# A change to a kernel

A Trainium2 kernel in Tile. Each change is traced through the code before it is run; then its result is given, and at the end why.

## The inputs

From the reference program:

~~~python
D_MODEL = 1024
BATCH = 1
SEQ = 256
DEPTH = 2
N_MIXERS = 2
SB_HEADS = 16
SB_HEAD_DIM = D_MODEL // SB_HEADS
Q_BLOCK = 128
D_RNN = (D_MODEL * 5) // 4
LRU_BLOCKS = 10
LRU_BLOCK_W = D_RNN // LRU_BLOCKS
CONV_W = 4
LRU_C = 8.0
D_FF = ((8 * D_MODEL // 3 + 127) // 128) * 128
N_SUB = 3
MACARON_W = 0.5
EPS = 1e-6
N_SB_LAYERS = (DEPTH + 1) // 2
N_LRU_LAYERS = DEPTH // 2
kernel_name = "hybrid_stickbreak_rglru_macaron_adaln"
_drawn_inputs = setup_inputs
def setup_inputs(seed: int = 0) -> dict:
    key = jax.random.key(seed)
    ks = jax.random.split(key, 24)
    D = D_MODEL
    f32 = jnp.float32
    nrm = lambda k, shape, s: jax.random.normal(k, shape, f32) * s
    x = nrm(ks[0], (BATCH, SEQ, D), 1.0)
    c = nrm(ks[1], (BATCH, D), 1.0)
    mod_w = nrm(ks[2], (DEPTH, D, N_SUB * 3 * D), 0.2 * D ** -0.5)
    mod_b = nrm(ks[3], (DEPTH, N_SUB * 3 * D), 0.05)
    norm_g = 1.0 + nrm(ks[4], (DEPTH, N_SUB, D), 0.02)
    ffn_w_gu = nrm(ks[5], (DEPTH, 2, D, 2 * D_FF), D ** -0.5)
    ffn_w_down = nrm(ks[6], (DEPTH, 2, D_FF, D), D_FF ** -0.5)
    sb_w_qkv = nrm(ks[7], (N_SB_LAYERS, D, 3 * D), D ** -0.5)
    sb_w_o = nrm(ks[8], (N_SB_LAYERS, D, D), D ** -0.5)
    lru_w_in = nrm(ks[9], (N_LRU_LAYERS, D, 2 * D_RNN), D ** -0.5)
    lru_conv_w = nrm(ks[10], (N_LRU_LAYERS, CONV_W, D_RNN), CONV_W ** -0.5)
    lru_conv_b = nrm(ks[11], (N_LRU_LAYERS, D_RNN), 0.02)
    lru_w_r = nrm(ks[12], (N_LRU_LAYERS, LRU_BLOCKS, LRU_BLOCK_W, LRU_BLOCK_W), LRU_BLOCK_W ** -0.5)
    lru_b_r = nrm(ks[13], (N_LRU_LAYERS, D_RNN), 0.1)
    lru_w_i = nrm(ks[14], (N_LRU_LAYERS, LRU_BLOCKS, LRU_BLOCK_W, LRU_BLOCK_W), LRU_BLOCK_W ** -0.5)
    lru_b_i = nrm(ks[15], (N_LRU_LAYERS, D_RNN), 0.1)
    a_c = jax.random.uniform(ks[16], (N_LRU_LAYERS, D_RNN), f32, 0.9, 0.999)
    a0 = a_c ** (1.0 / LRU_C)
    lru_lambda = jnp.log(a0) - jnp.log1p(-a0)
    lru_w_out = nrm(ks[17], (N_LRU_LAYERS, D_RNN, D), D_RNN ** -0.5)
    final_norm_g = 1.0 + nrm(ks[18], (D,), 0.02)
    return {"x": x, "c": c, "mod_w": mod_w, "mod_b": mod_b, "norm_g": norm_g,
            "ffn_w_gu": ffn_w_gu, "ffn_w_down": ffn_w_down,
            "sb_w_qkv": sb_w_qkv, "sb_w_o": sb_w_o,
            "lru_w_in": lru_w_in, "lru_conv_w": lru_conv_w, "lru_conv_b": lru_conv_b,
            "lru_w_r": lru_w_r, "lru_b_r": lru_b_r, "lru_w_i": lru_w_i, "lru_b_i": lru_b_i,
            "lru_lambda": lru_lambda, "lru_w_out": lru_w_out, "final_norm_g": final_norm_g}
def setup_inputs(seed=0):
    import zlib
    import numpy as np
    out = dict(_drawn_inputs(seed))
    spreads = {}
    factors = {'lru_b_r': 8.0, 'lru_b_i': 3.405, 'final_norm_g': 2.909}
    for name, (base, spread) in spreads.items():
        noise = np.random.default_rng([zlib.crc32(name.encode()), seed]).standard_normal(out[name].shape)
        drawn = base * np.exp(spread * noise) if base else spread * noise
        out[name] = __import__('jax').numpy.asarray(drawn.astype(out[name].dtype))
    for name, factor in factors.items():
        out[name] = (out[name] * factor).astype(out[name].dtype)
    return out
~~~

## The kernel

This version passes the check below. Parts that the changes do not touch are left out, as marked.

~~~python
from contextlib import ExitStack
import concourse.bass as bass
import concourse.tile as tile
from concourse import mybir
from concourse._compat import with_exitstack
F32 = mybir.dt.float32
F32R = mybir.dt.float32r
BF16 = mybir.dt.bfloat16
AF = mybir.ActivationFunctionType
ALU = mybir.AluOpType
PSUM = bass.MemoryType.PSUM
P = 128
T = 256
TX = T + 2
D = 1024
KD = D // P
DFF = 2816
NF = DFF // P
DR = 1280
NR = DR // P
NB = NR // 2
S = 384
EPS = 1e-6
NEG = -1e30
LRU_C = 8.0
MAC = 0.5
CH = 2048
HALF = 1024
SQ = 8
NFIRST = 2
LAT0, RATE0, RATE = 950.0, 390.0, 360.0
SMALL = (0, 7)
EARLY, MID, LATE = 4, 4, 18
KICK0, PLAIN = (1, 3, 5, 7), 4
HXPAD, HKPAD, ARPAD = 112, 16, 56
SKIP = 1
KICKS = (2, 3, 7, 9, 11, 15, 19)
OFF_NG = 0
OFF_MB = OFF_NG + 6 * KD
OFF_FG = OFF_MB + 2 * 9 * KD
OFF_CW = OFF_FG + KD
OFF_CB = OFF_CW + 4 * NR
OFF_BR = OFF_CB + NR
OFF_BI = OFF_BR + NR
OFF_LAM = OFF_BI + NR
NPAR = OFF_LAM + NR
NP0 = OFF_MB + 3 * KD
TABLES = {
    "silu": "silu_and_others",
# ... lines 50 to 52 left out
    "exp": "exp_and_others",
    "gelu": "gelu_apprx_tanh_and_others",
}
TABLE_NS = 1283.0
CELL = P
LOOK, MARGIN = 6, 500.0
class Space:
    def __init__(self, name, cells, view, prev=()):
        self.name, self.cells, self.view, self.prev = name, cells, view, prev
        self.queue, self.head, self.live = [], 0, 0
        self.exclusive = False
        self.last = 0.0
        self.free = [0.0] * cells
    def fit(self, n):
        best = None
        for a in range(self.cells - n + 1):
            part = self.free[a : a + n]
            if None in part:
                continue
            t = max(part)
            if best is None or t < best[0]:
                best = (t, a)
        return best
    def drained(self):
        return self.head == len(self.queue) and self.live == 0
class Buf:
    def __init__(self, space=None, n=1, ap=None, name=""):
        self.space, self.n, self.fixed, self.name = space, n, ap, name
        self.at, self.uses, self.hist, self.all, self.users = None, 0, {}, [], []
    def __call__(self):
        return self.fixed if self.fixed is not None else self.space.view(self.at, self.n)
class Op:
    __slots__ = ("eng", "cost", "fn", "deps", "succ", "left", "ready", "allocs", "bufs", "table", "prio", "nominal",
                 "start", "end", "seq", "soft", "lat")
LAT = {"PE": 230.0, "ACT": 210.0, "DVE": 170.0, "DMA": 3500.0, "POOL": 200.0}
START = {"PE": 1170.0, "DVE": 2840.0, "ACT": 1960.0, "DMA": 2300.0}
SAME = {"PE": 0.0, "ACT": 140.0, "DVE": 60.0, "DMA": 0.0, "POOL": 100.0}
class Program:
    def __init__(self):
        self.ops, self.loads = [], {}
        self.pe = 0.0
    def op(self, eng, cost, fn, r=(), w=(), after=(), table=None, lat=None):
        o = Op()
        o.eng, o.cost, o.fn, o.table, o.lat = eng, cost, fn, table, lat
        o.deps, o.succ, o.allocs, o.seq = {}, [], [], len(self.ops)
        o.nominal = self.pe if eng == "PE" else None
        if eng == "PE":
            self.pe += cost
            self.last_pe = o
        bufs = set()
        for acc, write in ((r, False), (w, True)):
            for b in acc:
                b, part = b if isinstance(b, tuple) else (b, None)
                bufs.add(b)
                if write and b.space is not None and not b.hist:
                    o.allocs.append(b)
                    b.space.queue.append(b)
                parts = list(b.hist) if part is None else [part, None]
                for q in parts:
                    h = b.hist.get(q)
                    if h is None:
                        continue
                    if h[0] is not None:
                        o.deps[h[0]] = True
                    if write:
                        for x in h[1]:
                            o.deps.setdefault(x, False)
                if write:
                    if part is None:
                        b.hist = {None: [o, []]}
                    else:
                        b.hist[part] = [o, []]
                else:
                    b.hist.setdefault(part, [None, []])[1].append(o)
        for x in after:
            o.deps.setdefault(x, False)
        o.deps.pop(o, None)
        for b in bufs:
            b.uses += 1
            b.users.append(o)
            if b.space is not None and b.space.exclusive:
                for x in b.all:
                    if x.eng != eng:
                        o.deps[x] = True
                b.all.append(o)
        o.bufs = bufs
        self.ops.append(o)
        return o
    @staticmethod
    def lag(a, b, data):
        if a.eng == b.eng:
            return SAME[a.eng] if data else 0.0
        return (a.lat or LAT[a.eng]) if data else 100.0
    def schedule(self):
# ... lines 147 to 153 left out
        for sp in spaces:
# ... lines 155 to 182 left out
        table = None
# ... lines 184 to 317 left out
        return sorted(order, key=lambda o: o.start)
def c_act(n, psum=False, ptr=0):
    return (51.0 if psum else 93.0) + 0.8333 * n + 93.0 * ptr
def c_dve(n):
    return 68.0 + 1.042 * n
def c_mm(n, passes=3):
    return (432.0 if passes == 4 else 114.0 * passes) * max(n, 256) / 256
def c_dma(n, rate=RATE):
    return n * P * 4 / rate + 20.0
@with_exitstack
def trunk(ctx, tc, xT, cb, par, modw, gu0, gu, wdn, qk, wv, wo, win, wri, wout, out):
    nc = tc.nc
    act, dve, pe, pool, sp = nc.scalar, nc.vector, nc.tensor, nc.gpsimd, nc.sync
    ctx.enter_context(tc.manual_schedule())
    pr = Program()
    const = ctx.enter_context(tc.tile_pool(name="const", bufs=1))
    psum = ctx.enter_context(tc.tile_pool(name="ps", bufs=1, space=PSUM))
    def f32(ap):
        return ap.bitcast(F32)
    def ring(name, n, cols, dt=F32, pl=const, pitch=0):
        if pitch:
            whole = pl.tile([P, n * pitch], dt, tag=name, name=name)
            tiles = [whole[:, i * pitch : i * pitch + cols] for i in range(n)]
        else:
            tiles = [pl.tile([P, cols], dt, tag=f"{name}{i}", name=f"{name}{i}") for i in range(n)]
        return Space(name, n, lambda at, _: tiles[at]), tiles
# ... lines 344 to 349 left out
    const.tile([P, HXPAD], F32, tag="pad0", name="pad0")
    hxr, _ = ring("hx", 20, TX, F32R, pitch=320)
    const.tile([P, HKPAD], F32, tag="pad2", name="pad2")
# ... lines 353 to 362 left out
    xbr, xbt = ring("xb", 2, T + 4)
    phase = {"tiles": None, "stack": None, "now": -1}
    phases = []
    def new_phase(r_cells, f_cells, dts=(F32R, F32)):
        k = len(phases)
        prev = phases[-1]["spaces"] if phases else ()
        ph = {"size": (r_cells, f_cells), "dts": dts}
        def view(which):
            def v(at, n):
                enter(k)
                return phase["tiles"][which][:, at * CELL : (at + n) * CELL]
            return v
        ph["spaces"] = tuple(
            Space(f"ph{k}{n}", c, view(i), prev) for i, (n, c) in enumerate((("r", r_cells), ("f", f_cells))))
        phases.append(ph)
        return ph["spaces"]
    def enter(k):
        if phase["now"] == k:
            return
        assert phase["now"] == k - 1
        if phase["stack"] is not None:
            phase["stack"].close()
        st = ExitStack()
        pl = st.enter_context(tc.tile_pool(name=f"ph{k}", bufs=1, reuse_waits="tile"))
        tiles = []
        for n, c, dt in zip("rf", phases[k]["size"], phases[k]["dts"]):
            tiles.append(pl.tile([P, c * CELL], dt, name=f"arena{n}{k}") if c else None)
        phase.update(tiles=tiles, stack=st, now=k)
    def fixed(name, cols, dt=F32):
        return const.tile([P, cols], dt, tag=name, name=name)
# ... lines 393 to 395 left out
    pars = Buf(ap=fixed("pars", NPAR))
# ... lines 397 to 424 left out
    psp = Buf(ap=fixed("psp", NR))
    def col(off, n=1):
        return pars()[:, off : off + n]
    for l in range(2):
# ... lines 429 to 432 left out
    gbias = Buf(ap=fixed("gbias", KD))
    fixed("pad1", ARPAD)
    def dma(dst, src, n, w, after=(), lat=None, rate=RATE):
        return pr.op("DMA", c_dma(n, rate), lambda: sp.dma_start(dst(), src), w=w, after=after, lat=lat)
    def act_dma(dst, src, r, w, lat=2600.0):
        return pr.op("ACT", 60.0, lambda: act.dma_start(dst(), src), r, w, lat=lat)
    def A(o, i, f, n, r, w, table=None, psum=False, ptr=0, after=(), **kw):
        def fn():
            act.activation(o(), i(), f, **{k: (v() if callable(v) else v) for k, v in kw.items()})
        return pr.op("ACT", c_act(n, psum, ptr), fn, r, w, after, table)
    def V(fn, n, r, w, cost=None, ptr=0):
        return pr.op("DVE", cost or c_dve(n) + 62.0 * ptr, fn, r, w)
    def load(src, n, name, chain=None, size=HALF, plain=0):
        raw = Buf(rawr, name=f"raw_{name}")
        part = None
        if chain is None:
            dma(lambda: raw()[:, :n], src, n, [raw])
        res = []
        for a in range(0, n, size):
            m = min(n - a, size)
            if chain is not None:
                part = a
                chain(lambda a=a, m=m: raw()[:, a : a + m], src[:, a : a + m], m, [(raw, a)])
            if len(res) < plain:
                res.append((raw, part))
                continue
            h, lo = Buf(whr, name=f"wh_{name}"), Buf(wlr, name=f"wl_{name}")
            def fh(h=h, a=a, m=m):
                act.activation(h()[:, :m], raw()[:, a : a + m], AF.Copy)
            def fl(h=h, lo=lo, a=a, m=m):
                dve.tensor_tensor(lo()[:, :m], raw()[:, a : a + m], f32(h()[:, :m]), ALU.subtract)
            pr.op("ACT", c_act(m), fh, [(raw, part)], [h])
            V(fl, m, [(raw, part), h], [lo])
            res.append((h, lo))
        return res
    class Acc:
        def __init__(self, name):
            self.b = Buf(banks, name=name)
            self.started = False
        def group(self, part, o, w, wc, xs, xc, stop, parts=(None,), passes=(0, 1, 2)):
# ... lines 473 to 476 left out
            xh, xl = xs
            def fn():
                seq = ((wh, xh), (wh, xl), (wl, xh))
                for n, i in enumerate(passes):
                    u, v = seq[i]
                    pe.matmul(o(b()), wc(u()), xc(v()), start=start and n == 0, stop=stop and n == len(passes) - 1,
                              skip_group_check=True)
# ... lines 484 to 490 left out
    def group32(acc, part, o, w, wc, x32, xc, n, stop):
        b = acc.b
        start = not acc.started
        acc.started = True
        pr.op("PE", c_mm(n, 4), lambda: pe.matmul(o(b()), wc(w()), xc(x32()), start=start, stop=stop, skip_group_check=True),
              [w, x32] + ([] if start else [(b, "start")]), [(b, part)] + ([(b, "start")] if start else []))
    def group(acc, part, o, w, wc, xs, xc, n, stop, parts=(None,)):
        xs_n[0] = n
        return acc.group(part, o, w, wc, xs, xc, stop, parts)
    def mod_tile(l, s, w, t, after=(), lat=None, rate=RATE, home=None):
        m = mraw[l, s, w]
        raw = home or Buf(modr)
        load_ = dma(raw, modw[l, (s * 3 + w) * KD + t], D, [raw], after, lat, rate)
        def fn():
            dve.scalar_tensor_tensor(raw(), raw(), 1.0, cact(), ALU.mult, ALU.mult, accum_out=m()[:, t : t + 1])
        V(fn, D, [raw, cact], [raw, (m, t)])
        return load_
# ... lines 508 to 510 left out
        rr = [(m, t) for t in range(t0, t0 + n)]
# ... lines 512 to 526 left out
    def add_square(gen, d):
        if d == 0:
            q = ssq[gen] = Buf(ssqr)
            A(q, x[d], AF.Square, T, [x[d]], [q])
            return
        q = Buf(sqr)
        A(q, x[d], AF.Square, T, [x[d]], [q])
        a = ssq[gen]
        if gen == "end" and d >= KD - 2:
            ssq[gen] = (a if isinstance(a, tuple) else (a,)) + (q,)
        else:
            V(lambda: dve.tensor_tensor(a(), a(), q(), ALU.add), T, [q, a], [a])
# ... lines 539 to 549 left out
        A(o, r, AF.Exp, T, [r], [o], table="lnexp", scale=-0.5)
        return o
    def scaled(gen, d):
        gs, sh = mfin[gen + (1,)], mfin[gen + (0,)]
        hi, lo = Buf(hxr), Buf(hxr)
        gcur.setdefault(gen, []).append((hi, lo))
        c = slice(d, d + 1)
        shc = lambda: sh()[:, c].to_broadcast([P, 2])
        A(lambda: hi()[:, T:], shc, AF.Copy, 2, [(sh, d)], [(hi, 1)])
        V(lambda: dve.tensor_tensor(lo()[:, T:], shc(), f32(hi()[:, T:]), ALU.subtract), 2, [(sh, d), (hi, 1)], [(lo, 1)])
        A(lambda: hi()[:, :T], x[d], AF.Copy, T, [x[d], (gs, d)], [(hi, 0)], ptr=1, scale=lambda: gs()[:, c])
        V(lambda: dve.scalar_tensor_tensor(lo()[:, :T], x[d](), gs()[:, c], f32(hi()[:, :T]), ALU.mult, ALU.subtract), T,
          [x[d], (gs, d), (hi, 0)], [(lo, 0)], ptr=1)
    def norm_chunk(gen, d, q, whole=False):
        gs, sh = mfin[gen + (1,)], mfin[gen + (0,)]
        hp, hi, lo = Buf(hpr), Buf(hxr), Buf(hxr)
# ... lines 566 to 576 left out
    def norm(gen, q):
        for d in range(KD):
            norm_chunk(gen, d, q)
        other_copy(gen)
    def other_copy(gen, after=()):
        hi, lo = hcur[gen][0]
        h2, l2 = hkick[gen] = Buf(hkr), Buf(hkr)
        A(h2, lambda: f32(hi()[:, :T]), AF.Copy, T, [hi], [h2], after=after)
        V(lambda: dve.tensor_copy(l2(), f32(lo()[:, :T])), T, [lo, h2], [l2])
    def down(l, s, nxt, srcs, ys, nlast, hook=None, post=None, n32=0, kicks=(0,)):
        accs = [Acc(f"acc_{l}_{s}_{i}") for i in range(5)]
        place = [(accs[d // 2], d % 2) for d in range(7)] + [(accs[4], 0)]
        gate = mfin[l, s, 2]
        n = len(srcs)
        ws = []
        def step(d, k):
            acc, j = place[d]
            y, yc = ys(k)
            o = lambda b: b[:, j * T : (j + 1) * T]
            if k < 2 * n32:
                c0 = (k % 2) * D + d * P
                group32(acc, j, o, ws[k], lambda u: u[:, c0 : c0 + P], y, lambda v: v[:, yc], T, False)
            else:
                group(acc, j, o, ws[k], lambda u: u[:, d * P : (d + 1) * P], y, lambda v: v[:, yc], T, k == 2 * n - 1)
        def residual(d):
            acc, j = place[d]
            def fn():
                dve.scalar_tensor_tensor(x[d](), acc.b()[:, j * T : (j + 1) * T], gate()[:, d : d + 1], x[d](), ALU.mult,
                                         ALU.add)
            V(fn, T, [(acc.b, j), (gate, d), x[d]], [x[d]], ptr=1)
            add_square(nxt, d)
            if nxt != "end":
                scaled(nxt, d)
            else:
                A(x[d], x[d], AF.Copy, T, [x[d], pars], [x[d]], ptr=1, scale=lambda: col(OFF_FG + d))
        for c in range(n):
            if c < n32:
                raw = Buf(rawr)
                dma(raw, srcs[c], CH, [raw])
                ws += [raw, raw]
            else:
                ws += load(srcs[c], CH, f"dn_{l}_{s}_{c}")
            if hook is not None and c < n - nlast - SKIP:
                hook(c)
            if c < n - nlast:
                for d in range(KD):
                    for k in (2 * c, 2 * c + 1):
                        step(d, k)
                        if d == 0 and k == 2 * c and c in kicks:
                            kick_op(*place[d])
            if post is not None:
                post(c)
        for ds in ((0, 1), (2, 3), (4, 5), (6,), (7,)):
            for d in ds:
                for k in range(2 * (n - nlast), 2 * n):
                    step(d, k)
            for d in ds:
                residual(d)
    def up(acc, ws, gen, kick=False):
        for k in range(KD):
            for g in range(2):
                c0 = (k % 4) * 256 + g * P
                h = hkick[gen] if kick and k == 0 and gen in hkick else hcur[gen][k]
                group(acc, (g, 0), lambda b, g=g: b[:, g * T : (g + 1) * T], ws[k // 4],
                      lambda u, c0=c0: u[:, c0 : c0 + P], h, lambda v: v[:, :T], T, k == KD - 1)
    def kick_op(acc, j, key=None):
        b = acc.b
        pr.op("PE", 130.0, lambda: pe.matmul(b()[:, j * T : j * T + 64], zero[:, :P], ident[:, :64], start=False, stop=False,
                                             skip_group_check=True), [(b, "start")], [(b, j if key is None else key)])
    def up_first(gen, ws, scale=(1.0, 1.0)):
        gx = gcur.pop(gen)
        accs = {}
        for i, w in enumerate(ws):
# ... lines 650 to 652 left out
            for k in range(KD):
                for g in range(2):
                    c0 = (k % 4) * 256 + g * P
                    group(accs[i][g], 0, lambda b: b[:, :TX], w[k // 4], lambda u, c0=c0: u[:, c0 : c0 + P], gx[k],
                          lambda v: v, TX, k == KD - 1, parts=(0, 1))
        def evict(i, g):
            b, t, c = accs[i][g].b, Buf(tr), Buf(bcr)
            V(lambda: dve.tensor_scalar(c()[:, :1], b()[:, T : T + 1], scale[g], None, ALU.mult), 1, [b], [c])
            V(lambda: dve.scalar_tensor_tensor(t(), b()[:, :T], scale[g], q(), ALU.mult, ALU.mult), T, [b, q], [t])
            return t, c, lambda: c()[:, :1]
# ... lines 663 to 665 left out
    def swiglu_tile(acc, y):
        b = acc.b
        sg, a = Buf(sgr), Buf(ar)
        A(sg, lambda: b()[:, :T], AF.Silu, T, [(b, (0, 0))], [sg], table="silu", psum=True)
        V(lambda: dve.tensor_tensor(a(), b()[:, T:], sg(), ALU.mult), T, [(b, (1, 0)), sg], [a])
        split(y, a, T)
    def split(y, a, n):
        A(y[0], a, AF.Copy, n, [a], [y[0]])
        V(lambda: dve.tensor_tensor(y[1](), a(), f32(y[0]()), ALU.subtract), n, [a, y[0]], [y[1]])
    def ffn(l, s, nxt, hook):
# ... lines 676 to 678 left out
        else:
            R, _ = new_phase(2 * NF * 2, 0)
        ys = []
        def tile_out():
            ys.append((Buf(R, 2), Buf(R, 2)))
            return ys[-1]
        if j == 0:
# ... lines 686 to 690 left out
            def early(k, w):
                if k == KD:
                    return
                last[:] = [mod_tile(0, 0, w, k, last, LAT0, RATE0, Buf(rows, 8))]
                m, f = mraw[0, 0, w], mfin[0, 0, w]
                mk, fk = (lambda: m()[:, k : k + 1]), (lambda: f()[:, k : k + 1])
                if w == 1:
                    A(fk, mk, AF.Identity, 1, [(m, k), (pars, 0), gb], [(f, k)], ptr=2, scale=lambda: col(goff + k),
                      bias=lambda: gb()[:, k : k + 1])
                else:
                    A(fk, mk, AF.Identity, 1, [(m, k), (pars, 0)], [(f, k)], ptr=1, bias=lambda: col(boff + k))
            def plain_group(acc, g, raw, part, c0):
                b, start = acc.b, g == 0
                acc.started = True
                pr.op("PE", c_mm(T, 4), lambda: pe.matmul(b()[:, g * T : (g + 1) * T], raw()[:, c0 : c0 + P], h0(),
                                                          start=start, stop=False, skip_group_check=True),
                      [(raw, part), h0] + ([] if start else [(b, "start")]),
                      [(b, (g, 0))] + ([(b, "start")] if start else []))
            xq, xq_parts = Buf(F, 14, name="xq"), (range(1, 2), range(2, 4), range(4, KD))
            def normed(ks):
                d0, n = ks[0], len(ks)
                V(lambda: dve.tensor_tensor(
                    (xq()[:, (d0 - 1) * T : (d0 - 1 + n) * T]).rearrange("p (d t) -> p d t", d=n),
                    xall[:, d0 * T : (d0 + n) * T].rearrange("p (d t) -> p d t", d=n),
                    q().unsqueeze(1).to_broadcast([P, n, T]), ALU.mult), n * T, [x[d] for d in ks] + [q], [(xq, d0)])
            def first_chunk(k):
                part = [ks[0] for ks in xq_parts if k in ks][0]
                gs, sh = mfin[0, 0, 1], mfin[0, 0, 0]
                hp, hi, lo = Buf(hpr), Buf(hxr), Buf(hxr)
                hcur.setdefault((0, 0), []).append((hi, lo))
                xk = lambda: (xq()[:, (k - 1) * T : k * T])
                for o in (lambda: hi()[:, :T], hp):
                    A(o, xk, AF.Identity, T, [(xq, part), (gs, k), (sh, k)], [hp if o is hp else hi], ptr=2,
                      scale=lambda: gs()[:, k : k + 1], bias=lambda: sh()[:, k : k + 1])
                V(lambda: dve.tensor_tensor(lo()[:, :T], hp(), f32(hi()[:, :T]), ALU.subtract), T, [hp, hi], [lo])
            early(0, 1)
            early(0, 0)
            for k in range(KD):
# ... lines 729 to 738 left out
                done = [0]
                def chain(dst, src, n, w):
                    chained(dst, src, n, w, RATE0)
                    done[0] += n
                    if done[0] % HALF == 0:
                        early(k + 1, 2 - done[0] // HALF)
# ... lines 745 to 756 left out
            R, _ = new_phase(2 * NF * 2, 0)
# ... lines 758 to 762 left out
            def first_out(g, gr, gc, u, ur, uc):
                sg, a = Buf(sgr), Buf(ar)
                A(sg, g, AF.Silu, T, [g, gr], [sg], table="silu", ptr=1, bias=gc)
                V(lambda: dve.scalar_tensor_tensor(a(), u(), uc(), sg(), ALU.add, ALU.mult), T, [u, ur, sg], [a], ptr=1)
                split(tile_out(), a, T)
# ... lines 768 to 776 left out
    def attention(l, s, nxt, hook):
        R, F = new_phase(88, 24)
        A(lam, lambda: col(OFF_LAM, NR), AF.Abs, NR, [pars], [lam], after=[pr.last_pe])
        A(lam, lam, AF.Exp, NR, [lam], [lam], table="lnexp", scale=-1.0)
        A(lam, lam, AF.Ln, NR, [lam], [lam], table="lnexp", bias=1.0)
# ... lines 782 to 786 left out
        def v_load(fp):
            vs[fp] = (Acc(f"v{fp}"), load(wv[fp], CH, f"v{fp}"))
        def v_mm(fp):
            acc, w = vs[fp]
            b = acc.b
            for k in range(KD):
                for tb in range(2):
# ... lines 794 to 797 left out
                    acc.started = True
                    def fn(start=start, k=k, tb=tb, hh=hh, hl=hl, wh=wh, wl=wl, c0=c0, b=b):
                        o = b()[:, tb * T : (tb + 1) * T]
                        for n, (u, v) in enumerate(((hh, wh), (hh, wl), (hl, wh))):
                            pe.matmul(o, u()[:, tb * P : (tb + 1) * P], v()[:, c0 : c0 + 256], start=start and n == 0,
                                      stop=k == KD - 1 and n == 2, skip_group_check=True)
                    pr.op("PE", c_mm(T), fn, [wh, wl, hh, hl] + ([] if start else [(b, "start")]),
                          [(b, tb)] + ([(b, "start")] if start else []))
        def v_out(fp):
            acc, _ = vs[fp]
            b = acc.b
            y = Buf(R, 4, name=f"vh{fp}"), Buf(R, 4, name=f"vl{fp}")
            rd = [(b, 0), (b, 1)]
            A(y[0], b, AF.Copy, 512, rd, [y[0]], psum=True)
            V(lambda: dve.tensor_tensor(y[1](), b(), f32(y[0]()), ALU.subtract), 512, rd + [y[0]], [y[1]])
            vs[fp] = y
        def q_load(f):
            return load(qk[f], CH, f"qk{f}")
        def q_proj(f):
# ... lines 817 to 819 left out
            if f < NFIRST:
                def put(g, t, rd, c):
                    cols = slice(g * T, (g + 1) * T)
                    A(lambda: y[0]()[:, cols], t, AF.Identity, T, [t, rd], [(y[0], g)], ptr=1, bias=c)
                    V(lambda: dve.scalar_tensor_tensor(y[1]()[:, cols], t(), c(), f32(y[0]()[:, cols]), ALU.add,
                                                       ALU.subtract), T, [t, rd, (y[0], g)], [(y[1], g)])
# ... lines 826 to 829 left out
            up(acc, q_load(f), (l, s), True)
            def put2(g, scale):
                b, rd = acc.b, (acc.b, (g, 0))
                cols = slice(g * T, (g + 1) * T)
                A(lambda: y[0]()[:, cols], lambda: b()[:, cols], AF.Copy, T, [rd], [(y[0], g)], psum=True, scale=scale)
                V(lambda: dve.scalar_tensor_tensor(y[1]()[:, cols], b()[:, cols], scale, f32(y[0]()[:, cols]), ALU.mult,
                                                   ALU.subtract), T, [rd, (y[0], g)], [(y[1], g)])
# ... lines 837 to 839 left out
        BL = (slice(0, T), slice(T, S))
        def blk(ap, i):
            return ap.rearrange("p (e s) -> p e s", e=2)[:, :, BL[i]]
        def hd(ap, e):
            return ap[:, e * S : (e + 1) * S]
        def scores(fs):
            ops = []
            for f in fs:
                qh, ql = qs.pop(f)
                zs[f] = Buf(banks), Buf(banks)
                def masked(b):
                    def fn():
                        diag = b().rearrange("p (e t) -> p e t", e=2)[:, :, :P]
                        pe.matmul(diag, ident, mask.rearrange("p (e t) -> p e t", e=2), start=True, stop=False,
                                  skip_group_check=True)
                    pr.op("PE", c_mm(T, 1), fn, [], [b])
                def products(zb=zs[f], qh=qh, ql=ql):
                    for i, (kc, qc) in enumerate(((slice(T, T + P), slice(0, T)), (slice(T + P, 2 * T), slice(P, T)))):
                        for n, (v, w) in enumerate(((qh, qh), (qh, ql), (ql, qh))):
                            for e in range(2):
                                rows = slice(e * 64, (e + 1) * 64)
                                pe.matmul(zb[e]()[:, BL[i]], v()[rows, kc], w()[rows, qc], start=False,
                                          stop=i == 1 and n == 2, skip_group_check=True)
# ... lines 863 to 865 left out
            def whole():
                for fn, _, _ in ops:
                    fn()
# ... lines 869 to 871 left out
        def softplus(f):
            u = Buf(F, 6, name=f"u{f}")
            for e in range(2):
                A(lambda e=e: hd(u(), e), lambda b=zs[f][e]: b()[:, :S], AF.Abs, S, [zs[f][e]], [(u, e)], psum=True)
            A(u, u, AF.Exp, W2, [u], [u], table="lnexp", scale=-1.0)
            A(u, u, AF.Ln, W2, [u], [u], table="lnexp", bias=1.0)
            for e in range(2):
                V(lambda e=e, b=zs[f][e]: dve.scalar_tensor_tensor(hd(u(), e), b()[:, :S], 0.0, hd(u(), e), ALU.max, ALU.add),
                  S, [zs[f][e], (u, e)], [(u, e)])
            y = ws_[f] = Buf(R, 6, name=f"sh{f}"), Buf(R, 6, name=f"sl{f}")
            split(y, u, W2)
        def sums(f):
            sp_ = ws_.pop(f)
            w = Buf(F, 6, name=f"w{f}")
            def head(e):
                b = zs[f][e]
                def fn():
                    for q in sp_:
                        pe.matmul(b()[:, :S], ntri, hd(q(), e), start=False, stop=False, skip_group_check=True)
                    for j, q in enumerate(sp_):
                        pe.matmul(b()[:, P:T], none_, hd(q(), e)[:, T:], start=False, stop=j == 1, skip_group_check=True)
                pr.op("PE", c_mm(S, 2) + c_mm(P, 2), fn, list(sp_), [b])
                A(lambda: hd(w(), e), lambda: b()[:, :S], AF.Exp, S, [b], [(w, e)], table="lnexp", psum=True)
# ... lines 895 to 899 left out
        def values(f):
            wh, wl = os_.pop(f)
            vh, vl = vs[f // 2]
            b = Buf(banks)
            def fn():
                for tb in range(2):
                    vc = slice(tb * T + (f % 2) * P, tb * T + (f % 2 + 1) * P)
                    o = b() if tb == 0 else b().rearrange("p (e t) -> p e t", e=2)[:, :, P:]
                    for i, (u, v) in enumerate(((vh, wh), (vh, wl), (vl, wh))):
                        pe.matmul(o, u()[:, vc], blk(v(), tb), start=tb == 0 and i == 0, stop=i == 2,
                                  skip_group_check=True)
# ... lines 911 to 918 left out
        def v_proj(fp):
            v_load(fp)
            v_mm(fp)
            v_out(fp)
        def q(f):
            hook(f)
            q_proj(f)
# ... lines 926 to 950 left out
        v_proj(3)
        values(4)
        sums(6)
        values(5)
        sums(7)
        def tail(c):
            if c == 1:
                values(6)
                values(7)
        down(l, s, nxt, [wo[:, 2 * c : 2 * c + 2, :].rearrange("p k d -> p (k d)") for c in range(4)],
             lambda k: (os_[k], slice(0, T)), 2, lambda c: hook(8 + c), tail, kicks=(1,))
    def rglru(l, s, nxt):
        N32 = 1
        R, F = new_phase(8 * (NB - N32), 86)
        xc, rr, th, gt, sig, wg, firsts = {}, {}, {}, {}, [], {}, []
        def of(t, n):
            return t[n // 2], n % 2, slice((n % 2) * T, (n % 2 + 1) * T)
        def conv(n, evict):
            xb = Buf(xbr)
            evict(n % 2, xb)
            if n % 2 == 0:
                xc[n // 2] = Buf(F, 4)
            c, e, cs = of(xc, n)
            V(lambda: dve.tensor_scalar(c()[:, cs], xb()[:, 1 : 1 + T], col(OFF_CW + n), col(OFF_CB + n), ALU.mult,
                                        ALU.add), T, [xb, pars], [(c, e)], ptr=2)
            for tap in range(1, 4):
                V(lambda tap=tap: dve.scalar_tensor_tensor(c()[:, cs], xb()[:, 1 + tap : 1 + tap + T],
                                                           col(OFF_CW + tap * NR + n), c()[:, cs], ALU.mult, ALU.add), T,
                  [xb, pars, (c, e)], [(c, e)], ptr=1)
        def gates(n):
            acc = Acc(f"ri{n}")
            if n % 4 == 0:
                m = min(4, NR - n)
                w = wg[n // 4] = Buf(modr)
                dma(lambda: w()[:, : m * 256], wri[:, n : n + m].rearrange("p n c -> p (n c)"), m * 256, [w])
            w = wg[n // 4]
            c, e, cs = of(xc, n)
            if e == 0:
                rr[n // 2], th[n // 2] = Buf(F, 4), Buf(F, 4)
            r, t = rr[n // 2], th[n // 2]
            for g in range(2):
                c0 = (n % 4) * 256 + g * P
                b, start = acc.b, g == 0
                pr.op("PE", c_mm(T, 4), lambda g=g, c0=c0, start=start: pe.matmul(
                    b()[:, g * T : (g + 1) * T], w()[:, c0 : c0 + P], c()[:, cs], start=start, stop=True,
                    skip_group_check=True), [w, (c, e)] + ([] if start else [(b, "start")]),
                    [(b, g)] + ([(b, "start")] if start else []))
            i = Buf(sgr)
            sig.append(A(lambda: r()[:, cs], lambda: b()[:, :T], AF.Sigmoid, T, [(b, 0), pars], [(r, e)], table="sig",
                         psum=True, ptr=1, bias=lambda: col(OFF_BR + n)))
            sig.append(A(i, lambda: b()[:, T:], AF.Sigmoid, T, [(b, 1), pars], [i], table="sig", psum=True, ptr=1,
                         bias=lambda: col(OFF_BI + n)))
            sig.append(A(lambda: t()[:, cs], lambda: r()[:, cs], AF.Tanh, T, [(r, e), psp], [(t, e)], table="sig", ptr=1,
                         scale=lambda: psp()[:, n : n + 1]))
            V(lambda: dve.tensor_tensor(c()[:, cs], c()[:, cs], i(), ALU.mult), T, [(c, e), i], [(c, e)])
        def xb_proj(n2):
            if n2 == 0:
                firsts.append(up_first((l, s), [load(win[1, i], CH, f"xb{i}") for i in range(NFIRST)]))
            if n2 < NFIRST:
                ts = next(firsts[0])
                def evict(e, xb):
                    t, rd, c = ts[e]
                    A(lambda: xb()[:, 4:], t, AF.Identity, T, [t, rd], [xb], ptr=1, bias=c)
            else:
                acc = Acc(f"xb{n2}")
                up(acc, load(win[1, n2], CH, f"xb{n2}"), (l, s), True)
                def evict(e, xb):
                    A(lambda: xb()[:, 4:], lambda: acc.b()[:, e * T : (e + 1) * T], AF.Copy, T, [(acc.b, (e, 0))], [xb],
                      psum=True)
            for e in range(2):
                conv(2 * n2 + e, evict)
        def gate_proj(n2):
            acc = Acc(f"gt{n2}")
            up(acc, load(win[0, n2], CH, f"gt{n2}"), (l, s), True)
            b = acc.b
            g = gt[n2] = Buf(F, 4)
            A(g, b, AF.Copy, 2 * T, [(b, (0, 0)), (b, (1, 0))], [g], psum=True)
        for n2 in range(NB):
            xb_proj(n2)
            if n2 >= 2:
                gates(2 * n2 - 4)
                gates(2 * n2 - 3)
        gate_proj(0)
        for n in range(6, NR):
            gates(n)
        exps, sqs, ys = [], [], []
        def decay(n2):
            r, t, q = rr[n2], th[n2], Buf(F, 4)
            for e in range(2):
                n, cs = 2 * n2 + e, slice(e * T, (e + 1) * T)
                exps.append(A(lambda cs=cs: r()[:, cs], lambda cs=cs: r()[:, cs], AF.Exp, T, [(r, e), nsp], [(r, e)],
                              table="exp", ptr=1, scale=lambda n=n: nsp()[:, n : n + 1], after=sig))
            A(q, r, AF.Square, 2 * T, [(r, 0), (r, 1)], [q])
            tt = [(t, 0), (t, 1)]
            V(lambda: dve.scalar_tensor_tensor(t(), q(), 1.0, t(), ALU.add, ALU.mult), 2 * T, [q] + tt, tt)
        def scan(n2):
            r, t, c = rr[n2], th[n2], xc[n2]
            tt, cc = [(t, 0), (t, 1)], [(c, 0), (c, 1)]
            sqs.append(A(t, t, AF.Sqrt, 2 * T, tt, tt, table="sqrt", after=exps))
            V(lambda: dve.tensor_tensor(c(), c(), t(), ALU.mult), 2 * T, cc + tt, cc)
            for e in range(2):
                cs = slice(e * T, (e + 1) * T)
                V(lambda cs=cs: dve.tensor_tensor_scan(t()[:, cs], r()[:, cs], c()[:, cs], 0.0, ALU.mult, ALU.add), T,
                  [(c, e), (r, e)], [(t, e)])
        def output(n2):
            g, t = gt[n2], th[n2]
            A(g, g, AF.Gelu_apprx_tanh, 2 * T, [g], [g], table="gelu", after=sqs)
            tt = [(t, 0), (t, 1)]
            V(lambda: dve.tensor_tensor(t(), t(), g(), ALU.mult), 2 * T, tt + [g], tt)
            if n2 < N32:
                y = t
            else:
                y = Buf(R, 4), Buf(R, 4)
                A(y[0], t, AF.Copy, 2 * T, tt, [y[0]])
                V(lambda: dve.tensor_tensor(y[1](), t(), f32(y[0]()), ALU.subtract), 2 * T, tt + [y[0]], [y[1]])
            for e in range(2):
                ys.append((y, slice(e * T, (e + 1) * T)))
        for n2 in range(NB):
            decay(n2)
        for n2 in range(NB):
            scan(n2)
        for n2 in range(1, NB):
            gate_proj(n2)
        for n2 in range(NB):
            output(n2)
        down(l, s, nxt, [wout[:, 2 * c : 2 * c + 2, :].rearrange("p k d -> p (k d)") for c in range(NB)],
             lambda k: ys[k], 2, n32=N32, kicks=(N32,))
    def final():
        q = rstd("end")
        def put(d0, n, queue):
            o = xall[:, d0 * T : (d0 + n) * T].rearrange("p (d t) -> p d t", d=n)
            xs = x[d0 : d0 + n]
            V(lambda: dve.tensor_tensor(o, o, q().unsqueeze(1).to_broadcast([P, n, T]), ALU.mult), n * T, xs + [q], xs)
            if queue == "SP":
                pr.op("DMA", c_dma(n * T), lambda: sp.dma_start(out[:, d0 : d0 + n, :], o), xs, [])
            else:
                act_dma(lambda: out[:, d0 : d0 + n, :], o, xs, [])
        for d0, n, queue in ((0, 1, "SP"), (1, 1, "ACT"), (2, 2, "SP"), (4, 2, "ACT"), (6, 1, "SP"), (7, 1, "ACT")):
            put(d0, n, queue)
    last = []
    def chained(dst, src, n, w, rate=RATE):
        last[:] = [dma(dst, src, n, w, last, LAT0, rate)]
    spare = Buf(banks)
    def warm(n, after=()):
        def fn():
            for _ in range(n):
                pe.matmul(spare()[:, :T], zero[:, :P], zero, start=True, stop=True, skip_group_check=True)
        pr.op("PE", n * 109.0, fn, [], [spare], after)
    def first_loads(F):
        c, b, halves = Buf(modr), [Buf(banks), Buf(banks)], []
        act_dma(lambda: pars()[:, :NP0], par[:, :NP0], [], [(pars, 0)])
        last[:] = [pr.op("DMA", 1000.0, lambda: sp.dma_start(c()[:1, :], cb), [], [c], last, lat=-900.0)]
        warm(EARLY)
        for h in range(2):
            cs = slice(h * 512, (h + 1) * 512)
            pr.op("PE", 1870.0, lambda h=h, cs=cs: pe.matmul(b[h]()[:, :], ones[:1, :], c()[:1, cs], start=True, stop=True),
                  [c], [b[h]])
            halves.append(A(lambda cs=cs: cact()[:, cs], b[h], AF.Silu, 512, [b[h]], [(cact, h)], table="silu", psum=True))
        warm(MID, [pr.last_pe])
        V(lambda: dve.scalar_tensor_tensor(gbias(), col(OFF_MB + KD, KD), 1.0, col(OFF_NG, KD), ALU.add, ALU.mult), KD,
          [(pars, 0)], [gbias])
        pairs = []
        for h, scalar_ in enumerate(((0,), (2, 3))):
            d = 4 * h
            o = xall[:, d * T : (d + 4) * T].rearrange("p (d t) -> p d t", d=4)
            chained(lambda o=o: o, xT[:, d : d + 4, :], 4 * T, x[d : d + 4], RATE0)
            sq = Buf(F, 8)
            vector_ = [i for i in range(4) if i not in scalar_]
            i0, i1 = vector_[0] * T, (vector_[-1] + 1) * T
            xs = lambda a, b, d=d: xall[:, d * T + a : d * T + b]
            V(lambda sq=sq, i0=i0, i1=i1, xs=xs: dve.tensor_tensor(sq()[:, i0:i1], xs(i0, i1), xs(i0, i1), ALU.mult),
              i1 - i0, [x[d + i] for i in vector_], [(sq, "V")])
            for i in scalar_:
                A(lambda sq=sq, i=i: sq()[:, i * T : (i + 1) * T], x[d + i], AF.Square, T, [x[d + i]], [(sq, i)],
                  after=[halves[h]])
            p = Buf(F, 4)
            V(lambda sq=sq, p=p: dve.tensor_tensor(p(), sq()[:, : 2 * T], sq()[:, 2 * T :], ALU.add), 2 * T,
              [(sq, "V")] + [(sq, i) for i in scalar_], [p])
            pairs += [(p, slice(0, T)), (p, slice(T, 2 * T))]
        ssq[0, 0] = tuple(pairs)
    parts = [(0, 0, 2), (0, 1, 1), (0, 1, 0), (0, 1, 2), (0, 2, 1), (0, 2, 0), (0, 2, 2)]
    parts += [(1, i, w) for i in range(3) for w in (1, 0, 2)]
    todo = [(key, t) for key in parts for t in range(KD)]
    rate = {0: (1.5, SQ, 30), 1: (1.5, 0, 9), 2: (1.3, 0, 32), 3: (1.3, 0, 32)}
    due = {0: 24, 1: 48, 2: 72, 3: len(todo)}
    def hook(ph):
        r, lo, hi = rate[ph]
        done = [0.0]
        def fn(pos):
            if pos < lo:
                return
            done[0] += r * (pos - done[1] if len(done) > 1 else 1)
            done[1:] = [pos]
            while todo and (done[0] >= 1.0 or (pos >= hi and len(parts) * KD - len(todo) < due[ph])):
                done[0] -= 1.0
                key, t = todo.pop(0)
                mod_tile(*key, t, after=[pr.last_pe])
                if t == KD - 1:
                    mod_final(*key)
        return fn
    ffn(0, 0, (0, 1), hook(0))
    attention(0, 1, (0, 2), hook(1))
    ffn(0, 2, (1, 0), hook(2))
    ffn(1, 0, (1, 1), hook(3))
    rglru(1, 1, (1, 2))
    assert not todo
    ffn(1, 2, "end", lambda f: None)
    final()
    order = pr.schedule()
    for o in order:
        for t in pr.loads.get(o, []):
            act.preload_act_table_set(TABLES[t])
        o.fn()
    phase["stack"].close()
def _layout(i):
    import numpy as np
    def cols(v):
        return np.asarray(v).reshape(-1, P).T
    c = np.ascontiguousarray
    a = {}
    a["xT"] = c(i["x"].reshape(T, KD, P).transpose(2, 1, 0))
    a["cb"] = c(i["c"].reshape(1, D))
    a["par"] = c(np.concatenate(
        [cols(i[n]) for n in ("norm_g", "mod_b", "final_norm_g", "lru_conv_w", "lru_conv_b", "lru_b_r", "lru_b_i",
                              "lru_lambda")], axis=1))
# ... lines 1176 to 1190 left out
_INS = ["xT", "cb", "par", "modw", "gu0", "gu", "wdn", "qk", "wv", "wo", "win", "wri", "wout"]
def kernel(**inputs):
# ... lines 1193 to 1198 left out
    for name in _INS:
        a = laid[name]
        arrays[f"in_{name}"] = a
        args.append(nc.dram_tensor(f"in_{name}", a.shape, mybir.dt.from_np(a.dtype), kind="ExternalInput").ap())
    args.append(nc.dram_tensor("out_0", (P, KD, T), F32, kind="ExternalOutput").ap())
# ... lines 1204 to 1209 left out
~~~

## The check

Each version is built for the chip and then run in the instruction-level simulator with its race detector on. The run must end, and the outputs must be finite and agree with the reference within bounds. A version can fail by a data race, a semaphore race, a deadlock, NaN or inf, wrong values, a read of memory that it has not written, or a refusal by the build. The simulator fills memory that was never written with NaN and refuses most reads of bytes that still belong to an earlier tile. Tile gives a tile its slot at its first write; tiles of one tag take their slots in the order in which the code first writes them, while other ready work may be reordered; a deadlock over slots is found when the kernel is built.

## Change 1, to the kernel above

~~~diff
--- before.py
+++ after.py
@@ -85,7 +85,7 @@
     __slots__ = ("eng", "cost", "fn", "deps", "succ", "left", "ready", "allocs", "bufs", "table", "prio", "nominal",
                  "start", "end", "seq", "soft", "lat")
 LAT = {"PE": 230.0, "ACT": 210.0, "DVE": 170.0, "DMA": 3500.0, "POOL": 200.0}
-START = {"PE": 1170.0, "DVE": 2840.0, "ACT": 1960.0, "DMA": 2300.0}
+START = {"PE": 1170.0, "DVE": 2840.0, "ACT": 1960.0, "DMA": 2900.0}
 SAME = {"PE": 0.0, "ACT": 140.0, "DVE": 60.0, "DMA": 0.0, "POOL": 100.0}
 class Program:
     def __init__(self):
@@ -960,23 +960,36 @@
         down(l, s, nxt, [wo[:, 2 * c : 2 * c + 2, :].rearrange("p k d -> p (k d)") for c in range(4)],
              lambda k: (os_[k], slice(0, T)), 2, lambda c: hook(8 + c), tail, kicks=(1,))
     def rglru(l, s, nxt):
-        N32 = 1
-        R, F = new_phase(8 * (NB - N32), 86)
+        N32 = 0
+        KEEP, TAPACT, SQACT = 2, False, (2, 3, 4)
+        R, F = new_phase(8 * (NB - N32), 86 - 4 * KEEP)
         xc, rr, th, gt, sig, wg, firsts = {}, {}, {}, {}, [], {}, []
         def of(t, n):
             return t[n // 2], n % 2, slice((n % 2) * T, (n % 2 + 1) * T)
-        def conv(n, evict):
-            xb = Buf(xbr)
-            evict(n % 2, xb)
+        def conv(n, evict=None, acc=None):
             if n % 2 == 0:
                 xc[n // 2] = Buf(F, 4)
             c, e, cs = of(xc, n)
-            V(lambda: dve.tensor_scalar(c()[:, cs], xb()[:, 1 : 1 + T], col(OFF_CW + n), col(OFF_CB + n), ALU.mult,
-                                        ALU.add), T, [xb, pars], [(c, e)], ptr=2)
-            for tap in range(1, 4):
-                V(lambda tap=tap: dve.scalar_tensor_tensor(c()[:, cs], xb()[:, 1 + tap : 1 + tap + T],
-                                                           col(OFF_CW + tap * NR + n), c()[:, cs], ALU.mult, ALU.add), T,
-                  [xb, pars, (c, e)], [(c, e)], ptr=1)
+            if acc is None:
+                xb = Buf(xbr)
+                evict(n % 2, xb)
+                src, rd, own = (lambda a, m: xb()[:, 4 - a : 4 - a + m]), [xb], True
+            else:
+                b, o = acc.b, (n % 2) * T
+                src, rd, own = (lambda a, m: b()[:, o : o + m]), [(b, (n % 2, 0))], False
+            if TAPACT or acc is not None:
+                A(lambda: c()[:, cs], lambda: src(0, T), AF.Identity, T, rd + [pars], [(c, e)], ptr=2, psum=acc is not None,
+                  scale=lambda: col(OFF_CW + 3 * NR + n), bias=lambda: col(OFF_CB + n))
+            else:
+                V(lambda: dve.tensor_scalar(c()[:, cs], src(0, T), col(OFF_CW + 3 * NR + n), col(OFF_CB + n), ALU.mult,
+                                            ALU.add), T, rd + [pars], [(c, e)], ptr=2)
+            for tap in range(3):
+                back = 3 - tap
+                z = 0 if own else back
+                def fn(tap=tap, back=back, z=z):
+                    u = c()[:, e * T + z : (e + 1) * T]
+                    dve.scalar_tensor_tensor(u, src(back, T - z), col(OFF_CW + tap * NR + n), u, ALU.mult, ALU.add)
+                V(fn, T, rd + [pars, (c, e)], [(c, e)], ptr=1)
         def gates(n):
             acc = Acc(f"ri{n}")
             if n % 4 == 0:
@@ -1011,27 +1024,29 @@
                 def evict(e, xb):
                     t, rd, c = ts[e]
                     A(lambda: xb()[:, 4:], t, AF.Identity, T, [t, rd], [xb], ptr=1, bias=c)
+                for e in range(2):
+                    conv(2 * n2 + e, evict)
             else:
                 acc = Acc(f"xb{n2}")
                 up(acc, load(win[1, n2], CH, f"xb{n2}"), (l, s), True)
-                def evict(e, xb):
-                    A(lambda: xb()[:, 4:], lambda: acc.b()[:, e * T : (e + 1) * T], AF.Copy, T, [(acc.b, (e, 0))], [xb],
-                      psum=True)
-            for e in range(2):
-                conv(2 * n2 + e, evict)
+                for e in range(2):
+                    conv(2 * n2 + e, acc=acc)
         def gate_proj(n2):
             acc = Acc(f"gt{n2}")
             up(acc, load(win[0, n2], CH, f"gt{n2}"), (l, s), True)
             b = acc.b
+            if n2 >= NB - KEEP:
+                gt[n2] = b
+                return
             g = gt[n2] = Buf(F, 4)
             A(g, b, AF.Copy, 2 * T, [(b, (0, 0)), (b, (1, 0))], [g], psum=True)
         for n2 in range(NB):
             xb_proj(n2)
-            if n2 >= 2:
-                gates(2 * n2 - 4)
-                gates(2 * n2 - 3)
+            if n2 >= 3:
+                gates(2 * n2 - 6)
+                gates(2 * n2 - 5)
         gate_proj(0)
-        for n in range(6, NR):
+        for n in range(4, NR):
             gates(n)
         exps, sqs, ys = [], [], []
         def decay(n2):
@@ -1040,7 +1055,10 @@
                 n, cs = 2 * n2 + e, slice(e * T, (e + 1) * T)
                 exps.append(A(lambda cs=cs: r()[:, cs], lambda cs=cs: r()[:, cs], AF.Exp, T, [(r, e), nsp], [(r, e)],
                               table="exp", ptr=1, scale=lambda n=n: nsp()[:, n : n + 1], after=sig))
-            A(q, r, AF.Square, 2 * T, [(r, 0), (r, 1)], [q])
+            if n2 in SQACT:
+                A(q, r, AF.Square, 2 * T, [(r, 0), (r, 1)], [q])
+            else:
+                V(lambda: dve.tensor_tensor(q(), r(), r(), ALU.mult), 2 * T, [(r, 0), (r, 1)], [q])
             tt = [(t, 0), (t, 1)]
             V(lambda: dve.scalar_tensor_tensor(t(), q(), 1.0, t(), ALU.add, ALU.mult), 2 * T, [q] + tt, tt)
         def scan(n2):
@@ -1051,12 +1069,18 @@
             for e in range(2):
                 cs = slice(e * T, (e + 1) * T)
                 V(lambda cs=cs: dve.tensor_tensor_scan(t()[:, cs], r()[:, cs], c()[:, cs], 0.0, ALU.mult, ALU.add), T,
-                  [(c, e), (r, e)], [(t, e)])
+                  [(c, e), (r, e)], [(t, e)], 600.0)
         def output(n2):
             g, t = gt[n2], th[n2]
-            A(g, g, AF.Gelu_apprx_tanh, 2 * T, [g], [g], table="gelu", after=sqs)
             tt = [(t, 0), (t, 1)]
-            V(lambda: dve.tensor_tensor(t(), t(), g(), ALU.mult), 2 * T, tt + [g], tt)
+            if n2 >= NB - KEEP:
+                b, g = g, rr[n2]
+                rg = [(g, 0), (g, 1)]
+                A(g, b, AF.Gelu_apprx_tanh, 2 * T, [(b, (0, 0)), (b, (1, 0))], rg, table="gelu", psum=True, after=sqs)
+            else:
+                rg = [g]
+                A(g, g, AF.Gelu_apprx_tanh, 2 * T, [g], [g], table="gelu", after=sqs)
+            V(lambda: dve.tensor_tensor(t(), t(), g(), ALU.mult), 2 * T, tt + rg, tt)
             if n2 < N32:
                 y = t
             else:
@@ -1098,8 +1122,8 @@
         pr.op("PE", n * 109.0, fn, [], [spare], after)
     def first_loads(F):
         c, b, halves = Buf(modr), [Buf(banks), Buf(banks)], []
-        act_dma(lambda: pars()[:, :NP0], par[:, :NP0], [], [(pars, 0)])
-        last[:] = [pr.op("DMA", 1000.0, lambda: sp.dma_start(c()[:1, :], cb), [], [c], last, lat=-900.0)]
+        act_dma(lambda: c()[:1, :], cb, [], [c], 300.0)
+        act_dma(lambda: pars()[:, :NP0], par[:, :NP0], [], [(pars, 0)], 4800.0)
         warm(EARLY)
         for h in range(2):
             cs = slice(h * 512, (h + 1) * 512)
@@ -1107,8 +1131,6 @@
                   [c], [b[h]])
             halves.append(A(lambda cs=cs: cact()[:, cs], b[h], AF.Silu, 512, [b[h]], [(cact, h)], table="silu", psum=True))
         warm(MID, [pr.last_pe])
-        V(lambda: dve.scalar_tensor_tensor(gbias(), col(OFF_MB + KD, KD), 1.0, col(OFF_NG, KD), ALU.add, ALU.mult), KD,
-          [(pars, 0)], [gbias])
         pairs = []
         for h, scalar_ in enumerate(((0,), (2, 3))):
             d = 4 * h
@@ -1126,12 +1148,19 @@
             p = Buf(F, 4)
             V(lambda sq=sq, p=p: dve.tensor_tensor(p(), sq()[:, : 2 * T], sq()[:, 2 * T :], ALU.add), 2 * T,
               [(sq, "V")] + [(sq, i) for i in scalar_], [p])
-            pairs += [(p, slice(0, T)), (p, slice(T, 2 * T))]
+            if h == 0:
+                pairs += [(p, slice(0, T)), (p, slice(T, 2 * T))]
+            else:
+                one = Buf(F, 2)
+                fold = V(lambda p=p: dve.tensor_tensor(one(), p()[:, :T], p()[:, T:], ALU.add), T, [p], [one])
+                pairs.append((one, slice(0, T)))
         ssq[0, 0] = tuple(pairs)
+        pr.op("DVE", 80.0, lambda: dve.scalar_tensor_tensor(gbias(), col(OFF_MB + KD, KD), 1.0, col(OFF_NG, KD), ALU.add,
+                                                            ALU.mult), [(pars, 0)], [gbias], [fold])
     parts = [(0, 0, 2), (0, 1, 1), (0, 1, 0), (0, 1, 2), (0, 2, 1), (0, 2, 0), (0, 2, 2)]
     parts += [(1, i, w) for i in range(3) for w in (1, 0, 2)]
     todo = [(key, t) for key in parts for t in range(KD)]
-    rate = {0: (1.5, SQ, 30), 1: (1.5, 0, 9), 2: (1.3, 0, 32), 3: (1.3, 0, 32)}
+    rate = {0: (1.2, SQ, 30), 1: (1.5, 0, 9), 2: (1.3, 0, 32), 3: (1.3, 0, 32)}
     due = {0: 24, 1: 48, 2: 72, 3: len(todo)}
     def hook(ph):
         r, lo, hi = rate[ph]
~~~

### Trace

**Step 1. The hunks in order.**
- `START["DMA"]` goes from 2300.0 to 2900.0. This is a number of the scheduler's model.
- `rglru`: `N32` goes 1 to 0. `KEEP, TAPACT, SQACT` are new. The phase arena goes from (32, 86) to (40, 78) cells.
- `conv`: the SBUF path is reindexed, and a new path reads the projection bank directly in PSUM.
- `xb_proj`: `n2 >= NFIRST` no longer copies into `xb`.
- `gate_proj`: for `n2` 3 and 4, `gt[n2]` is the PSUM bank itself.
- `gates` runs one trip later.
- `decay`: the square moves to DVE for `n2` 0 and 1. `scan` gets a cost of 600.
- `output`: the last two Gelus read the bank and write `rr[n2]`.
- `first_loads`: `cb` and `par` both go on the ACT queue, the second pair sum is folded, and `gbias` is moved.
- `rate[0]`: 1.5 becomes 1.2.

**Step 2. The conv indices, SBUF path.** Are the taps still paired with the same columns? `src(a, m)` is `xb[:, 4-a : 4-a+m]`. The opening op reads `xb[4:260]` with weight row 3. Tap 0 has `back` 3 and reads `xb[1:257]`; tap 1 reads `xb[2:258]`; tap 2 reads `xb[3:259]`. The old code read `1 + tap` with row `tap`, so tap 3 read column 4. The pairs are the same and only the order of addition differs. `own` is True, so `z` is 0 and the padding columns are read as before. Bias enters once.

**Step 3. The conv indices, PSUM path.** For `n` = 5, `o` = 256 and `e` = 1. ACT writes `c[256:512]` from `b[256:512]`, scaled and biased. Tap 0 has `z` = 3: `u` is `c[259:512]`, 253 columns, and `src(3, 253)` is `b[256:509]`. So position t takes x[t-3], and positions 0 to 2 get nothing, which is what zero padding gives. For `n` = 4 the start is 0 and the same holds. The read stays inside its half of the bank. `tap`, `back` and `z` are default arguments; `src`, `c`, `e` and `b` belong to one call of `conv`. The indices agree.

**Step 4. Legality and order on that bank.** The DVE op takes one PSUM tensor, an SBUF column and an SBUF tensor. The Trainium skill's PSUM page allows VectorE at most one tensor input from PSUM, and pointer scalars do not count. The output is SBUF fp32. ACT (`e` = 1) and DVE (`e` = 0) touch one bank. If `banks` is exclusive, as `if x.eng != eng: o.deps[x] = True` provides, the order lists them apart; Tile also serializes two engines on a bank. `up` is listed wholly before the reads, so both halves are finished.

**Step 5. Arena cells.** Is F at 78 enough? `xc`, `rr` and `th` take 5 × 4 each, 60 cells. `gt` now has three SBUF entries, 12 cells. That is 72, and one `q` of 4 makes 76. During `decay` only `gt[0]` exists, so 64 plus three `q`. Every block is 4 cells and `fit` prefers the lowest tie, so blocks stay aligned: 19 fit. R needs five pairs of 4 + 4, exactly 40, and `new_phase` gives 8 × 5. Total cells 118 before and after.

**Step 6. The kept banks.** Can holding two banks stop the PE? `gate_proj(3)` and `(4)` are listed after `scan`. Their banks are freed by a Gelu that waits on the `sqs`, and those depend on `exps`, `sig` and the convs, all listed earlier. `down`'s five accumulators are listed after the outputs, so no Gelu waits on them. The number of banks and the slot rules in `schedule` are partly left out. With eight banks per partition, two held leave room for the gate and conv accumulators listed before. No cycle appears in the printed edges.

**Step 7. Gelu into `rr`.** Does it overwrite decay values still needed? `scan` reads `(r, e)` and each read is appended to the history; the Gelu writes `(g, 0)` and `(g, 1)` with `g = rr[n2]`, so it depends on both scans. `Buf.uses` counts it, so the cells live on. The final multiply reads `rg`, the same parts. ACT reads 512 fp32 columns, one bank, as the old Copy did.

**Step 8. `gates` coverage.** Trip `n2` = 3 runs gates 0 and 1; trip 4 runs 2 and 3; then `range(4, NR)` runs 4 to 9. Each of ten once. Weight loads fall at 0, 4 and 8, each before its users.

**Step 9. `N32` = 0 in `down`.** `k < 0` is never true, so all steps use `group`, and `load` supplies pairs. `n2 < N32` is never true, so `ys` are all pairs. `kicks` becomes `(0,)`: the kick follows the first `step(0, 0)`, which started the bank.

**Step 10. `decay` square.** DVE `r * r` writes `q`, same operands as before, SBUF only, after both Exps through `(r, 0)` and `(r, 1)`. Nothing is lost.

**Step 11. First loads.** `c` is written by `act_dma(lambda: c()[:1, :], cb, ...)`, and the PE op still lists `[c]`. `last` is now empty at the first `chained`, which makes `after` empty and is harmless. The changed `lat` values only feed the model; Tile puts in the semaphores. `fold` is set when `h` = 1, before `gbias` uses it. `one` has 2 cells, 256 columns, and is bound once. `gbias` is still produced within `first_loads`, after `(pars, 0)`. The sum now has three entries: `p` halves of `h` = 0, and `one` which holds both halves of `h` = 1, so all eight chunks are counted. The loop over the tuple is in `rstd`, partly left out; the `"end"` generation already gives it a tuple of three.

**Step 12. `rate[0]` = 1.2.** Are 24 modulation tiles listed before the first `down` residuals? From `pos` 8, position 28 gives 21 × 1.2 = 25.2, and position 30 forces `due`. Suspicion on the next phase: attention's printed `down` hook runs only for `c < 4 - 2 - 1`, so `pos` 8; with `q` at 0 to 7 that is 9 × 1.5, 13 tiles, while 48 are wanted and `hi` is 9. Then phase 0 would have to supply 35. For the passing 1.5, positions 8 to 29 give 33, which would already fall short. So the printed calls alone cannot be the whole pacing; the ffn hook calls and the attention lines 926 to 950 are left out. It stays open: fewer tiles in phase 0 could leave `(0, 2, 0)` late or trip `assert not todo`.

**Step 13. Weighing.** No printed access is unordered, out of range or illegal. The riskiest new access is the DVE tap reading `b[o : o+T-z]` in PSUM, closed by `u = c()[:, e * T + z : (e + 1) * T]` for the shift and by the bank's exclusive dependencies for the order. The open doubt is the slower hook of step 12, whose deciding lines are not printed. A pass is forecast.

Verdict before the run: it passes the check (chance of passing: 75 in 100).

### Result

The version read memory that it had not written, or went out of bounds.

~~~text
RuntimeError: Attempt to read data for sbuf tensor mf020_166 (id: 80) accessed memory that's uninitialized
~~~

## Trying a fix

Step 12 names this fault: `mf020` is `mfin[0, 2, 0]`, read by `scaled` before its finals. `rate[0]` = 1.2 set it off. The repair must reach 48 at attention's last printed call, position 8; `hi` = 9 never fires. Setting it to 8 keeps 1.2.

~~~diff
--- before.py
+++ after.py
@@ -1161,5 +1161,5 @@
     parts += [(1, i, w) for i in range(3) for w in (1, 0, 2)]
     todo = [(key, t) for key in parts for t in range(KD)]
-    rate = {0: (1.2, SQ, 30), 1: (1.5, 0, 9), 2: (1.3, 0, 32), 3: (1.3, 0, 32)}
+    rate = {0: (1.2, SQ, 30), 1: (1.5, 0, 8), 2: (1.3, 0, 32), 3: (1.3, 0, 32)}
     due = {0: 24, 1: 48, 2: 72, 3: len(todo)}
     def hook(ph):
~~~

At position 8 the loop now lists tiles until 48 of 128 are taken, so `mod_final` for (0, 2, 1) and (0, 2, 0) precedes the residuals of attention's `down`. `assert not todo` already held with fewer tiles, so later phases only gain. The short burst uses the `modr` ring and depends on earlier PE work, which should form no cycle. The remaining risk is a fault in `rglru`, which the failed run may not have reached. Chance of passing: 82 in 100.

The patched version passed the check.

The run confirms that forcing 48 tiles at position 8 is enough, and that `rglru` and `first_loads` as changed pass the check with it; no hunk was tested alone, and the patched version was not run on a chip. It cures the fault and keeps 1.2. It gives up only some spreading of attention's modulation loads. Whether `hi` = 32 is ever reached in phases 2 and 3 rests on ffn hook calls that are not printed.

## Why change 1 failed

The rule comes from the code: `op` orders a read only after writes already listed. When `h = b.hist.get(q)` is None it continues without an edge, so a shift column must be listed as written before `scaled` reads it. `(0, 2, 0)` is sixth in `parts`, hence 6 × 8 = 48.

Before the change nothing but the rate protected this, since `due[1]` = 48 was not enforced at the last printed position. The calls of `q` are in left-out lines; if they cover 0 to 7, attention's nine positions yield 13 tiles, so phase 0 had to supply 35. A chip would use leftover bytes as the shift, so it is harmed.

The trace in hindsight. Step 12 found the place and then let it go. It had position 8 as the last, 13 tiles, 48 wanted, `hi` = 9, and even "could leave `(0, 2, 0)` late". It dismissed the sum because the passing 1.5 "would already fall short", and assumed further pacing in lines that are not printed.

The pass of the old kernel was instead a measurement: if attention gives 13 tiles, phase 0 had to give at least 35, so at least 24 positions at 1.5. If the ffn hook calls number the 22 up tiles from 0 and then the down chunks 22, 24 and so on by twos up to 36, they span 29 positions from `lo` = 8. At 1.2 those give 34 tiles, and 34 + 13 = 47 is under 48, while 43 + 13 = 56 at 1.5 is not. Step 12's own range, 8 to 29, was likely too short.

Its alternative, `assert not todo`, is not the symptom met: that line is checked while the kernel is traced, and this version got past it. Step 13 then gave the one open doubt too little weight against the closed ones. Its sentence "No printed access is unordered" missed the fault: the read of the shift in `scaled` was listed before its writer and so had no edge to it.

To carry over. When a change lowers a pacing rate for work that produces a buffer, count the items delivered before the first reader, and check that the forced catch-up (`pos >= hi`) is reachable by the hook's last position; a read listed before its writer gets no dependency here.
